# A change to a kernel

A Trainium2 kernel in Tile for eight cores. Each change is traced through the code before it is run; then its result is given, and at the end why.

## The inputs

From the reference program:

~~~python
D_MODEL = 1024
BATCH = 1
SEQ = 2048
DEPTH = 1
CHUNK = 64
D_MIX = D_MODEL
HEAD_DIM = 64
N_HEADS_A = 8
N_HEADS_B = 8
D_A = N_HEADS_A * HEAD_DIM
D_B = N_HEADS_B * HEAD_DIM
SG_BLOCK = 128
Q_BLOCK = 128
D_FF = 2816
CONV_W = 3
EPS = 1e-6
D_IN = 2 * D_A + 3 * D_B + N_HEADS_B
kernel_name = "hymba_gmlp_fox_convffn"
_drawn_inputs = setup_float32
def setup_float32(seed: int = 0) -> dict:
    key = jax.random.key(0)
    ks = jax.random.split(key, 14)
    L = DEPTH
    nrm = jax.random.normal
    return {
        "x": nrm(ks[0], (BATCH, SEQ, D_MODEL), jnp.float32),
        "norm_mix_g": 1.0 + 0.02 * nrm(ks[1], (L, D_MODEL), jnp.float32),
        "w_in": nrm(ks[2], (L, D_MODEL, D_IN), jnp.float32) * D_MODEL ** -0.5,
        "f_bias": 3.0 + 0.5 * nrm(ks[3], (L, N_HEADS_B), jnp.float32),
        "sg_ln_g": 1.0 + 0.02 * nrm(ks[4], (L, N_HEADS_A, HEAD_DIM), jnp.float32),
        "sg_w": nrm(ks[5], (L, N_HEADS_A, SG_BLOCK, SG_BLOCK), jnp.float32) * SG_BLOCK ** -0.5,
        "sg_b": 1.0 + 0.1 * nrm(ks[6], (L, N_HEADS_A, SG_BLOCK), jnp.float32),
        "w_out": nrm(ks[7], (L, D_MIX, D_MODEL), jnp.float32) * D_MIX ** -0.5,
        "norm_ffn_g": 1.0 + 0.02 * nrm(ks[8], (L, D_MODEL), jnp.float32),
        "w_up": nrm(ks[9], (L, D_MODEL, 2 * D_FF), jnp.float32) * D_MODEL ** -0.5,
        "w_conv": nrm(ks[10], (L, CONV_W, 2 * D_FF), jnp.float32) * CONV_W ** -0.5,
        "b_conv": 0.02 * nrm(ks[11], (L, 2 * D_FF), jnp.float32),
        "w_down": nrm(ks[12], (L, D_FF, D_MODEL), jnp.float32) * D_FF ** -0.5,
        "norm_final_g": 1.0 + 0.02 * nrm(ks[13], (D_MODEL,), jnp.float32),
    }
def setup_float32(seed=0):
    import zlib
    import numpy as np
    out = dict(_drawn_inputs(seed))
    spreads = {}
    factors = {'norm_mix_g': 3.347,
     'sg_ln_g': 7.966,
     'norm_ffn_g': 12.255,
     'b_conv': 24.799,
     'norm_final_g': 20.645,
     'sg_b': 2.865}
    for name, (base, spread) in spreads.items():
        noise = np.random.default_rng([zlib.crc32(name.encode()), seed]).standard_normal(out[name].shape)
        drawn = base * np.exp(spread * noise) if base else spread * noise
        out[name] = __import__('jax').numpy.asarray(drawn.astype(out[name].dtype))
    for name, factor in factors.items():
        out[name] = (out[name] * factor).astype(out[name].dtype)
    return out
def setup_inputs():
    return {k: jnp.asarray(v).astype(jnp.bfloat16) for k, v in setup_float32(0).items()}
~~~

## The kernel

This version passes the check below. Parts that the changes do not touch are left out, as marked.

~~~python
import numpy as np
import concourse.bass as bass
from concourse import mybir
from concourse.kernels.custom_comms.operand import get_peer_info
from concourse.libnrt import PhysicalAddress, logical_to_physical_core_id
BF = mybir.dt.bfloat16
F32 = mybir.dt.float32
AF = mybir.ActivationFunctionType
ALU = mybir.AluOpType
AX = mybir.AxisListType
NEG = -1.0e30
EPS = 1e-6
GROUPS = [list(range(8))]
NJ = 22
def input_shard_spec():
    return {"x": (None, ("core_a", "core_b", "hbm"), None)}
def kernel(tc, ins, outs):
    ET = mybir.EngineType
    with tc.manual_schedule(engines={ET.PE, ET.Activation, ET.DVE, ET.SP}):
        _kernel(tc, ins, outs)
def _kernel(tc, ins, outs):
    nc = tc.nc
    out = outs[0]
    V, S, P, T = nc.vector, nc.scalar, nc.gpsimd, nc.tensor
    SYNC = mybir.DependencyInfo(mybir.DependencyClass.Sync, mybir.DependencyReason.DATA)
    def gate(dma, on):
        tc.add_manual_dep(dma.ins, on.ins.name, SYNC, reason="pace the weight loads")
    cpool_cm = tc.sbuf_pool(name="const", bufs=1)
    cpool = cpool_cm.__enter__()
    big_cm = tc.sbuf_pool(name="big", bufs=1)
    big = big_cm.__enter__()
    WO, LATE, X2 = 45056, 45056 + 16384, 45056 + 16384 + 24576
    xs = cpool.tile([128, 2, 1024], BF, name="xs")
    ident = cpool.tile([128, 128], BF, name="ident")
    mask_ts = cpool.tile([128, 128], BF, name="mask_ts")
    mask_st = cpool.tile([128, 128], BF, name="mask_st")
    w_out = big.tile([128, 8, 1024], BF, name="w_out", offset=WO)
    o_last = big.tile([128, 4, 7, 256], BF, name="o_last", offset=WO)
    w_up = [cpool.tile([128, 8, 2, 256], BF, name=f"w_up{c}") for c in range(8)]
    w_up += [big.tile([128, 8, 2, 256], BF, name=f"w_up{c}", offset=LATE + 8192 * (c - 8)) for c in range(8, 11)]
    x2 = big.tile([128, 2, 1024], F32, name="x2", offset=X2)
    prm_a = cpool.tile([128, 24], F32, name="prm_a")
    prm_b = cpool.tile([128, 88], F32, name="prm_b")
    prm_c = cpool.tile([128, 88], F32, name="prm_c")
    gfin = cpool.tile([128, 1024], BF, name="gfin")
    eps = cpool.tile([128, 1], F32, name="eps")
    mhalf = cpool.tile([128, 1], F32, name="mhalf")
    hm = [[cpool.tile([128, 4, 130], BF, name=f"hm{m}{h}") for h in range(2)] for m in range(2)]
    halo_s = cpool.tile([128, 16], BF, name="halo_s")
    halo_r = cpool.tile([128, 9, 16], BF, name="halo_r")
    w_vf = big.tile([128, 8, 520], BF, name="w_vf", offset=0)
    w_qk = [big.tile([128, 8, 512], BF, name=f"w_qk{w}", offset=8320 + 8192 * w) for w in range(2)]
    w_ua = [big.tile([128, 8, 512], BF, name=f"w_ua{w}", offset=8320 + 16384 + 8192 * w) for w in range(2)]
    PT = [big.tile([128, n * 512], BF, name=f"PT{n}", offset=o)
          for n, o in ((1, 31744), (2, 29696), (3, 26624), (4, 35840), (5, 21504), (6, 15360), (7, 8192), (8, 0))]
    w_dn = [big.tile([128, 2, 1024], BF, name=f"w_dn{c}", offset=4096 * c) for c in range(11)]
    r8 = lambda ap: ap.rearrange("(k p) -> k p", p=128)
    prm_in_a = cpool.tile([24, 128], BF, name="prm_in_a")
    fb = cpool.tile([128, 8], BF, name="fb")
# ... lines 60 to 72 left out
    def bank(b, name, dt=F32, n=1):
        turn["n"] += 1
        return pp.tile([128, (512 if dt == F32 else 1024) * n], dt, name=f"{name}_{turn['n']}", offset=2048 * b)
    with tc.sbuf_pool(name="st1", bufs=1) as sp:
        def ps_1(name, dt=F32):
            turn["A"] += 1
            return bank((turn["A"] - 1) % turn["mod"], name, dt)
        def ps_2(name, dt=F32):
            turn["B"] += 1
            return bank(3 + 2 * ((turn["B"] - 1) % 2), name, dt, 2)
        def ps_t(name, dt=F32):
            return bank(7, name, dt)
        prm_in_b = sp.tile([88, 128], BF, name="prm_in_b")
        prm_in_c = sp.tile([88, 128], BF, name="prm_in_c")
        sel = sp.tile([128, 2], F32, name="sel")
        ones = sp.tile([128, 128], F32, name="ones")
        negtri = sp.tile([128, 128], F32, name="negtri")
        negone = sp.tile([128, 128], F32, name="negone")
        lng = big.tile([128, 512], BF, name="lng", offset=LATE + 20544)
        sgw = big.tile([128, 8, 128], BF, name="sgw", offset=LATE + 21568)
        S.preload_act_table_set("natural_log_exp_and_others")
        warm = sp.tile([128, 512], BF, name="warm")
# ... lines 95 to 102 left out
        P.dma_start(out=sel[:], in_=nc.inline_tensor(sel_np, name="sel_tab")[:, :])
        P.affine_select(out=ident[:], in_=ones[:], pattern=[[-1, 128]], compare_op=ALU.is_equal, fill=0.0, base=0,
                        channel_multiplier=1)
        P.affine_select(out=negtri[:], in_=negone[:], pattern=[[1, 128]], compare_op=ALU.is_ge, fill=0.0, base=0,
                        channel_multiplier=-1)
        wps0 = ps_t("warm_ps")
        def warm_up(n):
            for _ in range(n):
                T.matmul(wps0[:, 0:512], lhsT=warm[:, 0:128], rhs=warm[:], start=True, stop=True)
# ... lines 112 to 117 left out
        qT = big.tile([128, 2048], BF, name="qT", offset=LATE)
        kT = big.tile([128, 2048], BF, name="kT", offset=LATE + 4096)
        vr = big.tile([128, 16, 65], BF, name="vr", offset=LATE + 8192)
        q_snd = big.tile([64, 8, 256], BF, name="q_snd", offset=LATE + 10272)
        k_snd = big.tile([64, 8, 256], BF, name="k_snd", offset=LATE + 14368)
        c_snd = sp.tile([24, 256], BF, name="c_snd")
        v_snd = big.tile([128, 8, 2, 65], BF, name="v_snd", offset=LATE + 18464)
# ... lines 125 to 131 left out
        zeros = sp.tile([128, 128], BF, name="zeros")
# ... lines 133 to 135 left out
        P.affine_select(out=mask_ts[:], in_=zeros[:], pattern=[[-1, 128]], compare_op=ALU.is_ge, fill=NEG, base=0,
                        channel_multiplier=1)
        P.affine_select(out=mask_st[:], in_=zeros[:], pattern=[[1, 128]], compare_op=ALU.is_ge, fill=NEG, base=0,
                        channel_multiplier=-1)
        P.dma_start(out=sgw[:], in_=ins["sg_w"][0].rearrange("h t s -> t h s"))
        P.dma_start(out=prm_in_a[8:16, :], in_=r8(ins["norm_ffn_g"][0]))
        P.dma_start(out=prm_in_a[16:24, :], in_=ins["sg_b"][0])
        junk = sp.tile([128, 1024], BF, name="junk")
        ss = sp.tile([128, 2], F32, name="ss")
        rs = sp.tile([128, 2], F32, name="rs")
        xn = sp.tile([128, 2, 1024], BF, name="xn")
        hT = sp.tile([128, 8, 256], BF, name="hT")
        tpa = ps_1("tpa", BF)
        T.transpose(tpa[:, 0:8], prm_in_a[0:8, :], ident[0:8, 0:8])
        S.activation(out=junk[:], in_=xs[:, 0, :], func=AF.Square, accum_out=ss[:, 0:1])
        V.tensor_tensor_reduce(out=xn[:, 1, :], in0=xs[:, 1, :], in1=xs[:, 1, :], scale=1.0, scalar=0.0, op0=ALU.mult,
                               op1=ALU.add, accum_out=ss[:, 1:2])
        S.activation(out=rs[:], in_=ss[:], func=AF.Ln, bias=eps[:], scale=1.0 / 1024)
        S.activation(out=rs[:], in_=rs[:], func=AF.Exp, scale=-0.5)
# ... lines 155 to 163 left out
        V.tensor_copy(out=prm_a[:, 0:8], in_=tpa[:, 0:8])
# ... lines 165 to 173 left out
        ls = sp.tile([128, 2, 8], F32, name="ls")
        fa = sp.tile([128, 2, 8], F32, name="fa")
        fe = sp.tile([128, 2, 8], F32, name="fe")
# ... lines 177 to 185 left out
        V.tensor_tensor(out=fa[:], in0=fps[:, 0:16].rearrange("p (m h) -> p m h", m=2),
                        in1=fb[:].unsqueeze(1).to_broadcast([128, 2, 8]), op=ALU.add)
        S.activation(out=fe[:], in_=fa[:], func=AF.Abs)
        S.activation(out=fe[:], in_=fe[:], func=AF.Exp, scale=-1.0)
        S.activation(out=fe[:], in_=fe[:], func=AF.Ln, bias=1.0)
        V.scalar_tensor_tensor(out=ls[:], in0=fa[:], scalar=0.0, in1=fe[:], op0=ALU.min, op1=ALU.subtract)
        ls3 = sp.tile([128, 2, 8, 3], F32, name="ls3")
# ... lines 193 to 200 left out
        ch = sp.tile([24, 256], BF, name="ch")
        cm = sp.tile([24, 256], BF, name="cm")
        r1 = sp.tile([24, 256], F32, name="r1")
        def decay():
            cps = ps_1("cps")
            l0 = ls3[:, 0].rearrange("p h a -> p (h a)")
            l1 = ls3[:, 1].rearrange("p h a -> p (h a)")
            T.matmul(cps[0:24, 0:128], lhsT=l0, rhs=negtri[:], start=True, stop=True)
            T.matmul(cps[0:24, 128:256], lhsT=l0, rhs=negone[:], start=True, stop=False)
            T.matmul(cps[0:24, 128:256], lhsT=l1, rhs=negtri[:], start=False, stop=True)
            V.tensor_copy(out=ch[:], in_=cps[0:24, 0:256])
            V.scalar_tensor_tensor(out=r1[:], in0=ch[:], scalar=sel[0:24, 0:1], in1=cps[0:24, 0:256], op0=ALU.mult, op1=ALU.add)
            V.tensor_copy(out=cm[:], in_=r1[:])
            V.scalar_tensor_tensor(out=c_snd[:], in0=cm[:], scalar=sel[0:24, 1:2], in1=r1[:], op0=ALU.mult, op1=ALU.add)
        for w, snd in ((0, q_snd), (1, k_snd)):
            scl = 0.125 if w == 0 else 1.0
            for cp in range(2):
# ... lines 218 to 223 left out
                for e in range(2):
# ... lines 225 to 228 left out
                    else:
                        V.tensor_scalar(out=dst, in0=src, scalar1=scl, scalar2=None, op0=ALU.mult)
                if w == 0 and cp == 0:
                    decay()
# ... lines 233 to 246 left out
        nmz = sp.tile([128, 16, 98], BF, name="nmz")
        P.memset(nmz[:].rearrange("p i c -> p (i c)").bitcast(F32), 0.0)
        u = sp.tile([128, 2, 512], BF, name="u")
        va = big.tile([128, 2, 512], F32, name="va", offset=X2)
        cen = big.tile([128, 2, 512], F32, name="cen", offset=X2 + 4096)
        vn = sp.tile([128, 2, 512], BF, name="vn")
        ua_ps = {}
        def ua(half, dst, m, k0=0, k1=8):
            if k0 == 0:
                ua_ps[half, m] = ps_2("uaps")
            ps = ua_ps[half, m]
            for k in range(k0, k1):
                T.matmul(ps[:, 0:512], lhsT=hT[:, k, m * 128:(m + 1) * 128], rhs=w_ua[half][:, k, :],
                         start=(k == 0), stop=(k == 7))
            if k1 == 8:
                S.activation(out=dst[:, m, :], in_=ps[:, 0:512], func=AF.Gelu)
        hv = lambda t: t[:].rearrange("p m (h d) -> p (m h) d", d=64)
        mu = sp.tile([128, 16], F32, name="mu")
        var = sp.tile([128, 16], F32, name="var")
        wT = sp.tile([128, 8, 128], BF, name="wT")
        pre = sp.tile([128, 8], F32, name="pre")
        tot = sp.tile([128, 8], F32, name="tot")
        selr = sp.tile([128, 128], F32, name="selr")
        oh = sp.tile([128, 8], BF, name="oh")
        om = sp.tile([128, 8], BF, name="om")
        o1 = sp.tile([128, 8], F32, name="o1")
        ol2 = sp.tile([128, 8, 2], BF, name="ol2")
# ... lines 274 to 276 left out
        def offsets():
            V.tensor_copy(out=tot[64:70, :], in_=kT[64:70, :].rearrange("p (r t) -> p r t", r=8)[:, :, 255])
            V.tensor_tensor_scan(out=pre[64:70, 1:8], data0=ones[64:70, 0:7], data1=tot[64:70, 0:7], initial=0.0,
                                 op0=ALU.mult, op1=ALU.add)
            ops = ps_1("ops")
            T.matmul(ops[:, 0:8], lhsT=selr[64:70, :], rhs=pre[64:70, :], start=True, stop=True)
            r3 = slice(64, 67)
            V.tensor_copy(out=oh[r3, :], in_=ops[r3, 0:8])
            V.scalar_tensor_tensor(out=o1[r3, :], in0=oh[r3, :], scalar=sel[r3, 0:1], in1=ops[r3, 0:8], op0=ALU.mult, op1=ALU.add)
            V.tensor_copy(out=om[r3, :], in_=o1[r3, :])
            for e in range(2):
                V.scalar_tensor_tensor(out=ol2[r3, :, e], in0=om[r3, :], scalar=sel[r3, 1:2], in1=o1[r3, :],
                                       op0=ALU.mult, op1=ALU.add)
            V.tensor_copy(out=kT[r3, :].bitcast(F32).rearrange("p (r t) -> p r t", r=8),
                          in_=ol2[r3].rearrange("p r e -> p (r e)").bitcast(F32).unsqueeze(2).to_broadcast([3, 8, 128]))
        part = big.tile([128, 16, 32], F32, name="part", offset=33792)
        def head_sums(dst):
            src, w = hv(va), 32
            while w > 1:
                P.tensor_tensor(out=part[:, :, 0:w], in0=src[:, :, 0:w], in1=src[:, :, w:2 * w], op=ALU.add)
                src, w = part, w // 2
            P.tensor_tensor(out=dst[:], in0=part[:, :, 0], in1=part[:, :, 1], op=ALU.add)
        ua(1, va, 0)
        offsets()
        ua(1, va, 1)
        def sg_cen():
            head_sums(mu)
            P.tensor_scalar(out=mu[:], in0=mu[:], scalar1=1.0 / 64, scalar2=None, op0=ALU.mult)
            P.tensor_tensor(out=hv(cen), in0=hv(va), in1=mu[:].unsqueeze(2).to_broadcast([128, 16, 64]), op=ALU.subtract)
        def sg_sq():
            P.tensor_tensor(out=va[:], in0=cen[:], in1=cen[:], op=ALU.mult)
        def sg_gain(x):
            m, c = x // 2, slice(256 * (x % 2), 256 * (x % 2) + 256)
            P.tensor_tensor(out=cen[:, m, c], in0=cen[:, m, c], in1=lng[:, c], op=ALU.mult)
        def sg_var():
            head_sums(var)
        def sg_vn():
            S.activation(out=var[:], in_=var[:], func=AF.Ln, bias=eps[:], scale=1.0 / 64)
            S.activation(out=var[:], in_=var[:], func=AF.Exp, scale=-0.5)
            P.tensor_tensor(out=hv(vn), in0=hv(cen), in1=var[:].unsqueeze(2).to_broadcast([128, 16, 64]), op=ALU.mult)
        def sg_wT():
            tpw = ps_1("tpw", BF)
            for h in range(8):
                T.transpose(tpw[:, h * 128:(h + 1) * 128], sgw[:, h, :], ident[:])
            V.tensor_copy(out=wT[:].rearrange("p h t -> p (h t)"), in_=tpw[:])
            P.memset(wT[64:128, :, 0:64], 0.0)
        def conv_prm():
            tpb = ps_1("tpb", BF)
            T.transpose(tpb[:, 0:88], prm_in_b[:], ident[0:88, 0:88])
            T.transpose(tpb[:, 128:216], prm_in_c[:], ident[0:88, 0:88])
            T.transpose(tpb[:, 256:280], prm_in_a[:], ident[0:24, 0:24])
            V.tensor_copy(out=prm_a[:, 8:24], in_=tpb[:, 264:280])
            V.tensor_copy(out=prm_b[:], in_=tpb[:, 0:88])
            V.tensor_copy(out=prm_c[:], in_=tpb[:, 128:216])
        o_snd = sp.tile([128, 16, 64], BF, name="o_snd")
        reduces = []
        pm_of, ov_of, rec_of, p2_of = {}, {}, {}, {}
        def p1_chunk(g, i, b0, b1):
            if g not in pm_of:
                pm_of[g] = sp.tile([128, 2, 4], F32, name="pm", tag="pm", bufs=3)
            ps = ps_1("p1")
            n = (b1 - b0) * 128
            diag = b1 == i + 1
            T.matmul(ps[:, 0:n], lhsT=qT[:, i * 128:(i + 1) * 128], rhs=kT[:, b0 * 128:b1 * 128], start=True, stop=not diag)
            if diag:
                T.matmul(ps[:, n - 128:n], lhsT=ident[:], rhs=mask_ts[:], start=False, stop=True)
            r = V.tensor_reduce(out=pm_of[g][:, i % 2, b0 // 4:b0 // 4 + 1], in_=ps[:, 0:n], axis=AX.X, op=ALU.max)
            reduces.append((n, r))
        def p1_max(g):
            V.tensor_reduce(out=nmz[:, 2 * g:2 * g + 2, 96], in_=pm_of[g][:, :, 0:g // 2 + 1], axis=AX.X, op=ALU.max)
        def rowmax(g):
            tr = ps_1("tr")
            for il in range(2):
                T.matmul(tr[0:97, il * 128:il * 128 + 128], lhsT=nmz[:, 2 * g + il, 0:97], rhs=ident[:], start=True, stop=True)
            V.tensor_copy(out=qT[96:97, g * 256:(g + 1) * 256], in_=tr[96:97, 0:256])
        def p2_half(g, c, h, x):
            if h == 0:
                p2_of[g, c] = bank(3 + 2 * x, "p2", n=2)
            ps = p2_of[g, c]
            pt = PT[g]
            q0 = g * 256
            n = 512 * h
            for b in range(4 * c + 2 * h, 4 * c + 2 * h + 2):
                diag = b >= 2 * g
                w = 128 if b == 2 * g + 1 else 256
                T.matmul(ps[:, n:n + w], lhsT=kT[:, b * 128:(b + 1) * 128], rhs=qT[:, q0 + 256 - w:q0 + 256],
                         start=True, stop=not diag)
                if diag:
                    T.matmul(ps[:, n:n + 128], lhsT=ident[:], rhs=mask_st[:], start=False, stop=True)
                n += w
            if h == 1 or 4 * c + 2 == 2 * g + 2:
                S.activation(out=pt[:, c * 1024:c * 1024 + n], in_=ps[:, 0:n], func=AF.Exp)
                return n
            return 0
        in_t = lambda g: g > 3 or g in (0, 2)
        def pv_part(g, il, b0, b1):
            pt = PT[g]
            if g not in ov_of:
                ov_of[g] = bank(7 if in_t(g) else 2, "ov")
                if g == 3:
                    turn["mod"] = 2
            ov = ov_of[g]
            i = 2 * g + il
            for b in range(b0, b1):
                o0 = b * 256 + (il * 128 if b < 2 * g + 1 else 0)
                T.matmul(ov[:, il * 65:il * 65 + 65], lhsT=pt[:, o0:o0 + 128], rhs=vr[:, b, :], start=(b == 0), stop=(b == i))
        def pv_rec(g):
            rec_of[g] = sp.tile([128, 2], F32, name="rec", tag="rec", bufs=2)
            V.reciprocal(out=rec_of[g][:], in_=ov_of[g][:, 0:130].rearrange("p (i d) -> p i d", i=2)[:, :, 64])
        def pv_norm(g):
            V.tensor_tensor(out=o_snd[:, 2 * g:2 * g + 2, :],
                            in0=ov_of[g][:, 0:130].rearrange("p (i d) -> p i d", i=2)[:, :, 0:64],
                            in1=rec_of[g][:].unsqueeze(2).to_broadcast([128, 2, 64]), op=ALU.mult)
        def attention(extra):
            p1 = [(g, i, b0, min(b0 + 4, i + 1)) for g in range(7, -1, -1) for i in (2 * g, 2 * g + 1) for b0 in range(0, i + 1, 4)]
# ... lines 392 to 395 left out
            a_free, b_free = [0.0, 0.0, 0.0], [0.0, 0.0]
            ready_q, ready_p, normed, ov_at, later = {}, {}, {8: 0.0}, {}, []
            left = lambda lst, g: sum(1 for x in lst if x[0] == g)
            hop = 110
            INF = 1e12
# ... lines 401 to 403 left out
            while p1 or p2 or pv:
                cand = []
                if p1:
                    cand.append((min(a_free) + hop, 1))
                if trq:
                    cand.append((max(trq[0][1], min(a_free) + hop), 0))
                if p2:
                    g, c, h = p2[0]
                    if h:
                        t = 0.0
                    elif g in ready_q:
                        t = max(ready_q[g], min(b_free) + hop)
                    else:
                        t = INF
                    cand.append((t, 3))
                if pv:
                    g = pv[0][0]
                    if g not in ready_p or (g <= 3 and p1):
                        t = INF
                    elif g > 3:
                        t = max(ready_p[g], normed[g + 1]) if g + 1 in normed else INF
                    else:
                        t = max([ready_p[g]] + [normed[x] for x in (g + 2,) if x in normed and x < 8]) if g == 3 or g + 2 in normed else INF
                        if g == 3 and g not in ov_at:
                            t = max(t, a_free[2] + hop)
                    cand.append((t, 2))
                now = [k for t, k in cand if t <= pe]
                if now:
                    k = min(now, key=lambda k: {0: 0, 1: 1, 2: 3, 3: 2 if act < pe + 250 else 4}[k])
                else:
                    t, k = min(cand + [(x[0], 9) for x in later])
                    assert t < INF
                    pe0, pe = pe, max(pe, t)
                for it in sorted([x for x in later if x[0] <= pe], key=lambda x: x[0]):
                    later.remove(it)
                    it[1](it[0])
                if not now and len(mixed) == 3 and fill and turn["mod"] == 2:
                    while fill and pe0 + 263 <= t + 100:
                        fill.pop(0)()
                        pe0 += 263
                    pe = max(pe, pe0)
                if k == 9:
                    continue
                if k == 0:
                    g, _ = trq.pop(0)
                    rowmax(g)
                    pe += 132
# ... lines 451 to 453 left out
                elif k == 1:
                    g, i, b0, b1 = p1.pop(0)
                    n = (b1 - b0) * 128
                    pe += n * 0.52 + (66 if b1 == i + 1 else 0)
                    x = a_free.index(min(a_free))
                    dve = max(dve, pe + hop) + 67 + 1.042 * n
                    a_free[x] = dve
                    p1_chunk(g, i, b0, b1)
                    lf = left(p1, g)
                    if not lf:
                        p1_max(g)
                        dve += 80
                        def mix(t, x):
                            nonlocal pe, dve
                            extra["mix", x]()
                            mixed.append(x)
                            pe = max(pe, t) + (270 if x < 2 else 540)
                            dve = max(dve, pe + hop) + (1100 if x < 2 else 700)
                            if x < 2:
                                later.append((dve + (hop if x else -500), lambda t: mix(t, x + 1)))
                        trq.append((g, dve + hop))
                        if g == 0:
                            later.append((dve + hop, lambda t: mix(t, 0)))
                    if (g, lf) in extra:
                        tp, ta, td = extra[g, lf]()
# ... lines 479 to 483 left out
                elif k == 3:
                    g, c, h = p2.pop(0)
                    if h == 0:
                        bx = b_free.index(min(b_free))
                        b_free[bx] = INF
                    n = p2_half(g, c, h, bx)
                    pe += (2 * 133) if 4 * c + 2 * h < 2 * g else 4 * 66 + 66
                    if n:
                        act = max(act, pe + hop) + 52 + n / 1.2
                        b_free[bx] = act
                    if not left(p2, g):
                        ready_p[g] = act + hop
                else:
                    g, il, b0, b1 = pv.pop(0)
                    if g == 3:
                        ov_at[g] = 2
                        a_free[2] = INF
                    pv_part(g, il, b0, b1)
                    pe += (b1 - b0) * 34
                    if not left(pv, g):
                        def rec(t, g=g):
                            nonlocal dve
                            pv_rec(g)
                            dve = max(dve, t) + 77
                            later.append((dve + hop, lambda t, g=g: norm(t, g)))
                        def norm(t, g):
                            nonlocal dve
                            pv_norm(g)
                            dve = max(dve, t) + 205
                            normed[g] = dve + hop
                        later.append((pe + hop, rec))
            while later:
                it = min(later, key=lambda x: x[0])
# ... lines 517 to 520 left out
        outa = sp.tile([128, 2, 512], BF, name="outa")
        mix_s = sp.tile([128, 2, 4, 128], BF, name="mix_s")
        mix_o = [sp.tile([128, 4, 128], BF, name=f"mix_o{m}") for m in range(2)]
        wps = {}
        def proj(m, nn, k0, k1):
            c = slice(nn * 512, nn * 512 + 512)
            for k in range(k0, k1):
                T.matmul(wps[m, nn][:], lhsT=mix_s[:, m, k, :] if k < 4 else mix_o[m][:, k - 4, :], rhs=w_out[:, k, c],
                         start=False, stop=(k == 7))
        def pre(m, nn, k):
            if k < 0:
                if (m, nn) == (1, 0):
                    load_early()
                wps[m, nn] = bank((3, 0)[m] + nn, "wps")
                T.matmul(wps[m, nn][:], lhsT=ident[:], rhs=xs[:, m, nn * 512:nn * 512 + 512], start=True, stop=False)
            else:
                proj(m, nn, k, k + 1)
        def sg_mix(hh):
            mx = ps_1("mx")
            for h in range(4):
                T.matmul(mx[:, h * 128:(h + 1) * 128], lhsT=wT[:, 4 * hh + h, :],
                         rhs=vn[:, :, 64 * (4 * hh + h):64 * (4 * hh + h) + 64], start=True, stop=True)
            for h4 in range(4):
                h = 4 * hh + h4
                V.scalar_tensor_tensor(
                    out=outa[:, :, 64 * h:64 * h + 64], in0=mx[:, h4 * 128:(h4 + 1) * 128].rearrange("p (m d) -> p m d", m=2),
                    scalar=prm_a[:, 16 + h:17 + h], in1=u[:, :, 64 * h:64 * h + 64], op0=ALU.add, op1=ALU.mult)
        def sg_out():
            tp = ps_1("tpo", BF)
            for m in range(2):
                for k in range(4):
                    T.transpose(tp[:, m * 512 + k * 128:m * 512 + (k + 1) * 128], outa[:, m, k * 128:(k + 1) * 128], ident[:])
            for m in range(2):
                V.tensor_copy(out=mix_s[:, m].rearrange("p k t -> p (k t)"), in_=tp[:, m * 512:m * 512 + 512])
        def ex(f, pe_cost, act_cost, dve_cost=0):
            f()
            return pe_cost, act_cost, dve_cost
        def u_part(x):
            ua(0, u, x // 4, 2 * (x % 4), 2 * (x % 4) + 2)
            if x == 7:
                S.preload_act_table_set("natural_log_exp_and_others")
        extra = {(7, 7 - x): lambda x=x: ex(lambda: u_part(x), 530, (0, 0, 0, 478, 0, 0, 0, 478 + 1283)[x]) for x in range(8)}
        sg_cen()
        extra[6, 4] = lambda: ex(sg_sq, 0, 0)
        for x, at in enumerate(((6, 3), (6, 2), (6, 1), (6, 0))):
            extra[at] = lambda x=x: ex(lambda: sg_gain(x), 0, 0)
        extra[5, 4] = lambda: ex(sg_wT, 530, 0, 1130)
        extra[4, 2] = lambda: ex(conv_prm, 270, 0, 360)
# ... lines 569 to 575 left out
        wo = ins["w_out"][0].rearrange("(k p) c -> p k c", p=128)
        early = [(w_out[:, 2 * h:2 * h + 2, :], wo[:, 2 * h:2 * h + 2, :]) for h in range(2)]
        wb = ins["w_out"][0, 512:1024, :].rearrange("(j s e d) c -> e s d j c", s=2, e=2, d=64)
        early += [(w_out[64 * s2:64 * s2 + 64, 4 + 2 * e:6 + 2 * e, :], wb[e, s2]) for e in range(2) for s2 in range(2)]
        ups = [[(w_up[c][:, :, a, :], up_g[:, :, a, 256 * c:256 * c + 256]) for a in range(2)] for c in range(11)]
        n_early = 5
        for c in range(n_early):
            early += ups[c]
        def load_early():
            total = sum(cst for cst, _ in reduces)
            acc, marks = 0, []
            for cst, r in reduces:
                marks.append((acc / total, r))
                acc += cst
            for li, (dst, src) in enumerate(early):
                d = nc.sync.dma_start(out=dst, in_=src)
                gate(d, [r for f, r in marks if f <= 0.85 * li / len(early)][-1])
        extra["fill"] = [lambda nn=nn, k=k: pre(1, nn, k) for nn in range(2) for k in range(-1, 4)]
        attention(extra)
        S.preload_act_table_set("silu_and_others")
        o_rcv = sp.tile([128, 2, 8, 64], BF, name="o_rcv")
        with tc.collective(replica_groups=GROUPS, shared_outs=[o_rcv[:]], sems=1) as cc:
            (s_o,) = cc.sems
            n = cc.remote_dma_broadcast_einops(
                o_rcv[:], o_snd[:].rearrange("p (s m) d -> p s m d", s=8), remote_sem=s_o, rearrange="R p S m d -> S p m R d")
            cc.wait_inc(s_o, n, acquire=[o_rcv[:]])
        ss2 = [[sp.tile([128, 1], F32, name=f"ss2{m}{h}") for h in range(2)] for m in range(2)]
        rs2 = [sp.tile([128, 1], F32, name=f"rs2{m}") for m in range(2)]
        gffn = sp.tile([128, 512], BF, name="gffn")
        P.dma_start(out=gffn[:], in_=ins["norm_ffn_g"][0, 0:512].partition_broadcast(128))
        xm = [[big.tile([128, 512], BF, name=f"xm{m}{h}", offset=40960 + 1024 * (2 * m + h)) for h in range(2)] for m in range(2)]
        tph = {}
        def square(m, nn):
            S.activation(out=junk[:, 0:512], in_=wps[m, nn][:], func=AF.Square, scale=1.0 / 32, accum_out=ss2[m][nn][:])
            if nn == 0:
                P.tensor_scalar(out=ss2[m][0][:], in0=ss2[m][0][:], scalar1=EPS, scalar2=None, op0=ALU.add)
            else:
                P.tensor_tensor(out=ss2[m][0][:], in0=ss2[m][0][:], in1=ss2[m][1][:], op=ALU.add)
                P.tensor_tensor(out=rs2[m][:], in0=ss2[m][0][:], in1=mhalf[:, 0:1], op=ALU.pow)
        def normed(m):
            V.scalar_tensor_tensor(out=xm[m][0][:], in0=wps[m, 0][:], scalar=rs2[m][:, 0:1], in1=gffn[:], op0=ALU.mult, op1=ALU.mult)
            S.activation(out=xm[m][1][:], in_=wps[m, 1][:], func=AF.Copy, scale=rs2[m][:, 0:1])
        def flip(m):
            for h in range(2):
                tph[m, h] = bank(((5, 6), (2, 7))[m][h], "tph", BF)
                for k in range(4):
                    T.transpose(tph[m, h][:, k * 128:(k + 1) * 128], xm[m][h][:, k * 128:(k + 1) * 128], ident[:])
        def gained(m):
            S.copy(out=hm[m][0][:, :, 2:130], in_=tph[m, 0][:, 0:512].rearrange("p (k t) -> p k t", k=4))
            V.tensor_tensor(out=hm[m][1][:, :, 2:130], in0=tph[m, 1][:, 0:512].rearrange("p (k t) -> p k t", k=4),
                            in1=prm_a[:, 12:16].unsqueeze(2).to_broadcast([128, 4, 128]), op=ALU.mult)
        rest = [lambda nn=nn, k=k: pre(0, nn, k) for nn in range(2) for k in range(-1, 4)]
        rest.pop(0)()
        tpo = [bank((6, 5)[m], "tpo2", BF) for m in range(2)]
        for m in (1, 0):
            for k in range(4):
                T.transpose(tpo[m][:, k * 128:(k + 1) * 128], o_rcv[:, m, 2 * k:2 * k + 2, :].rearrange("p r d -> p (r d)"), ident[:])
        arrive = V.tensor_copy(out=mix_o[1][:].rearrange("p k t -> p (k t)"), in_=tpo[1][:, 0:512])
        S.copy(out=mix_o[0][:].rearrange("p k t -> p (k t)"), in_=tpo[0][:, 0:512])
        rest.pop(0)()
        rest.pop(0)()
        for nn in range(2):
            proj(1, nn, 4, 8)
        square(1, 0)
        square(1, 1)
        for f in rest[0:2]:
            f()
        proj(0, 0, 4, 8)
        square(0, 0)
        normed(1)
        for f in rest[2:]:
            f()
        flip(1)
        proj(0, 1, 4, 8)
        gained(1)
        square(0, 1)
        for nn in range(2):
            V.tensor_copy(out=x2[:, 1, nn * 512:nn * 512 + 512], in_=wps[1, nn][:])
        normed(0)
        for h in range(2):
            P.tensor_copy(out=halo_s[:, 8 * h:8 * h + 8].rearrange("p (k t) -> p k t", k=4), in_=hm[1][h][:, :, 128:130])
        with tc.collective(replica_groups=GROUPS, shared_outs=[halo_r[:]], sems=1) as cc:
            (s_h,) = cc.sems
            n = cc.remote_dma_broadcast_einops(halo_r[:, 1:9, :], halo_s[:], remote_sem=s_h, repeat="R p f -> S p R f")
            cc.wait_inc(s_h, n, acquire=[halo_r[:]])
        dns = [(w_dn[c][:], dn[:, 2 * c:2 * c + 2, :]) for c in range(11)]
        nc.sync.dma_start(out=gfin[:], in_=ins["norm_final_g"][:].partition_broadcast(128))
        late = dns[0:4]
        for c in range(n_early, 11):
            late += ups[c] + ([dns[c - 1]] if c - 1 >= 4 else [])
        late.append(dns[10])
        for li, (dst, src) in enumerate(late):
            d = nc.sync.dma_start(out=dst, in_=src)
            if li == 0:
                gate(d, arrive)
    pid = nc.vector.partition_id()
    pid_sp = nc.sync.partition_id()
    def to_first(cc, pieces):
        for arm in tc.SwitchCoreId([mybir.EngineType.Pool]):
            rank = arm.logical % 8
            core = lambda r: PhysicalAddress.from_phys(
                logical_to_physical_core_id(arm.logical - rank + r, arm.node_id_4), node_id=arm.node_id_4)
            if rank:
                info = get_peer_info(arm.pa, core(0))
                for sem, dst, src in pieces:
                    cc.remote_dma(dst[:, rank - 1, :], src, remote_sem=sem, pid=info.peer_pid,
                                  routing_id=info.peer_routing_id, dma_engine_mask=info.peer_dma_mask)
            else:
                total = sum(bin(get_peer_info(core(r), core(0)).peer_dma_mask).count("1") for r in range(1, 8))
                cc.wait_entry_barrier(synchronizes=[dst for _, dst, _ in pieces])
                for sem, dst, _ in pieces:
                    cc.wait_inc(sem, total, acquire=[dst])
    with tc.sbuf_pool(name="ffn", bufs=1, reuse_waits="tile") as fp:
        accs = {}
        ups_n = [0]
        acts = {}
        def up_mm(ps, m, j, a, c0, c1):
            for k in range(8):
                T.matmul(ps[:, c0:c1], lhsT=w_up[j // 2][:, k, a, (j % 2) * 128:(j % 2) * 128 + 128],
                         rhs=hm[m][k // 4][:, k % 4, c0:c1], start=(k == 0), stop=(k == 7))
        def up_all(m, j, c0):
            pss = []
            for a in range(2):
                ps = bank((2, 7, 0, 1)[ups_n[0] % 4], "up")
                ups_n[0] += 1
                pss.append(ps)
                up_mm(ps, m, j, a, c0, 130)
            return pss
        def up(m, j, pss, prev):
            zs = []
            if prev is not None:
                gate_up(*prev)
            for a in range(2):
                ps = pss[a]
                c = a * NJ + j
                y = fp.tile([128, 128], F32, name=f"y{a}", tag=f"y{a}", bufs=3)
                S.activation(out=y[:], in_=ps[:, 2:130], func=AF.Identity, bias=prm_c[:, 44 + c:45 + c], scale=prm_c[:, c:c + 1])
                V.scalar_tensor_tensor(out=y[:], in0=ps[:, 1:129], scalar=prm_b[:, 44 + c:45 + c], in1=y[:],
                                       op0=ALU.mult, op1=ALU.add)
                z = fp.tile([128, 128], BF if a else F32, name=f"z{a}", tag=f"z{a}", bufs=3)
                V.scalar_tensor_tensor(out=z[:], in0=ps[:, 0:128], scalar=prm_b[:, c:c + 1], in1=y[:], op0=ALU.mult, op1=ALU.add)
                zs.append(z)
            return zs
        def gate_up(m, j, zs):
            sg = fp.tile([128, 128], BF, name="sg", tag="sg", bufs=3)
            S.activation(out=sg[:], in_=zs[0][:], func=AF.Silu)
            at = fp.tile([128, 128], BF, name="at", tag="at", bufs=9)
            P.tensor_tensor(out=at[:], in0=sg[:], in1=zs[1][:], op=ALU.mult)
            acts[m, j] = at
        def down(m, j):
            for nn in range(2):
                if j == 0:
                    accs[m, nn] = bank((3, 5)[m] + nn, "acc")
                T.matmul(accs[m, nn][:], lhsT=acts[m, j][:], rhs=w_dn[j // 2][:, j % 2, nn * 512:(nn + 1) * 512],
                         start=(j == 0), stop=(j == NJ - 1))
        def finish(m):
            x3 = fp.tile([128, 1024], F32, name="x3", tag="x3", bufs=1)
            xg = fp.tile([128, 1024], F32, name="xg", tag="xg", bufs=1)
            jk = fp.tile([128, 1024], BF, name="jk", tag="jk", bufs=1)
            sf = fp.tile([128, 4], F32, name="sf", tag="sf", bufs=2)
            sm = fp.tile([128, 1], F32, name="sm", tag="sm", bufs=2)
            y = fp.tile([128, 1024], BF, name="yo", tag="yo", bufs=2)
            last = m == 0
            n = 2 if last else 4
            w = 1024 // n
            q = lambda i, w=256: slice(i * w, i * w + w)
            def add(i):
                V.tensor_tensor(out=x3[:, q(i, w)], in0=accs[m, i * w // 512][:, i * w % 512:i * w % 512 + w], in1=x2[:, m, q(i, w)], op=ALU.add)
            def square(i):
                S.activation(out=jk[:, q(i, w)], in_=x3[:, q(i, w)], func=AF.Square, scale=1.0 / 32, accum_out=sf[:, i:i + 1])
            def gain(i):
                P.tensor_tensor(out=xg[:, q(i)], in0=x3[:, q(i)], in1=gfin[:, q(i)], op=ALU.mult)
            def bias(i):
                P.tensor_scalar(out=sf[:, i:i + 1], in0=sf[:, i:i + 1], scalar1=EPS, scalar2=None, op0=ALU.add)
            def scale():
                for i in range(1, n):
                    P.tensor_tensor(out=sf[:, 0:1], in0=sf[:, 0:1], in1=sf[:, i:i + 1], op=ALU.add)
                P.tensor_tensor(out=sm[:], in0=sf[:, 0:1], in1=mhalf[:, 0:1], op=ALU.pow)
            def mul(i):
                if not last:
                    P.tensor_scalar(out=y[:, q(i)], in0=xg[:, q(i)], scalar1=sm[:, 0:1], scalar2=None, op0=ALU.mult)
                elif i < 2:
                    S.activation(out=y[:, q(i)], in_=xg[:, q(i)], func=AF.Copy, scale=sm[:, 0:1])
                else:
                    V.scalar_tensor_tensor(out=y[:, q(i)], in0=x3[:, q(i)], scalar=sm[:, 0:1], in1=gfin[:, q(i)],
                                           op0=ALU.mult, op1=ALU.mult)
            def send():
                o3 = out[0].rearrange("(r m p) c -> m p r c", m=2, p=128)[m]
                if last:
                    order = (0, 2, 1, 3)
                    to_first(fcc, [(fcc.sems[i], o_last[:, i], y[:, q(i)]) for i in order])
                    with tc.If(pid_sp == 0):
                        nc.sync.dma_start(out=o3[:, 0, :], in_=y[:])
                        for i in order:
                            nc.sync.dma_start(out=o3[:, 1:8, q(i)], in_=o_last[:, i])
                else:
                    to_first(fcc, [(fcc.sems[4], o_first[:], y[:])])
                    with tc.If(pid_sp == 0):
                        nc.sync.dma_start(out=o3[:, 0, :], in_=y[:])
                        nc.sync.dma_start(out=o3[:, 1:8, :], in_=o_first[:])
            f = lambda g, *i: lambda: [g(x) for x in i]
            if last:
                return [f(add, 0), f(square, 0), f(gain, 0, 1), f(bias, 0), f(add, 1), f(square, 1), scale, f(mul, 0, 2, 1, 3), send]
            pcs = [f(add, 0)] + [lambda i=i: (add(i), square(i - 1), gain(i - 1)) for i in range(1, 4)]
            return pcs + [lambda: (square(3), gain(3), bias(0)), scale] + [f(mul, i) for i in range(4)] + [send]
        def halo():
            for h in range(2):
                V.tensor_copy(out=hm[0][h][:, :, 0:2],
                              in_=halo_r[:, :, 8 * h:8 * h + 8].rearrange("p r f -> p r f")[:, bass.ds(pid, 1), :].rearrange("p r (k t) -> p (r k) t", k=4))
        def first_half():
            flip(0)
            gained(0)
            S.copy(out=hm[1][0][:, :, 0:2], in_=hm[0][0][:, :, 128:130])
            V.tensor_copy(out=hm[1][1][:, :, 0:2], in_=hm[0][1][:, :, 128:130])
        def keep(m, nn):
            S.copy(out=x2[:, m, nn * 512:nn * 512 + 512], in_=wps[m, nn][:])
        o_first = fp.tile([128, 7, 1024], BF, name="o_first")
        fcc_cm = tc.collective(replica_groups=GROUPS, shared_outs=[o_last[:], o_first[:]], sems=5)
        fcc = fcc_cm.__enter__()
        steps = [(m, j) for m in (1, 0) for j in range(NJ)]
        pend, done = [], False
        nd, prev = 0, None
        for x, (m, j) in enumerate(steps):
            if x == NJ - 6:
                halo()
            if x == 0:
                pss = [up_all(1, 0, 2), up_all(1, 1, 2)]
                first_half()
                for jj in range(2):
                    for a in range(2):
                        up_mm(pss[jj][a], 1, jj, a, 0, 2)
            zs = up(m, j, pss[x] if x < 2 else up_all(m, j, 0), prev)
            while nd <= x - 3 - x // 11:
                down(*steps[nd])
                nd += 1
            prev = (m, j, zs)
            if x < 2:
                keep(0, x)
            if nd >= NJ and not done:
                done = True
                pend = finish(1)
            if pend:
                pend.pop(0)()
        gate_up(*prev)
        while nd < len(steps):
            down(*steps[nd])
            nd += 1
        for f in finish(0):
            f()
        fcc_cm.__exit__(None, None, None)
    pp_cm.__exit__(None, None, None)
    big_cm.__exit__(None, None, None)
    cpool_cm.__exit__(None, None, None)
~~~

## The check

Each version is built for the chip and then run in the instruction-level simulator with its race detector on. The run must end, and the outputs must be finite and agree with the reference within bounds. A version can fail by a data race, a semaphore race, a deadlock, NaN or inf, wrong values, a read of memory that it has not written, or a refusal by the build. The simulator fills memory that was never written with NaN and refuses most reads of bytes that still belong to an earlier tile. Tile gives a tile its slot at its first write; tiles of one tag take their slots in the order in which the code first writes them, while other ready work may be reordered; a deadlock over slots is found when the kernel is built.

## Change 1, to the kernel above

~~~diff
--- before.py
+++ after.py
@@ -599,9 +599,9 @@
             n = cc.remote_dma_broadcast_einops(
                 o_rcv[:], o_snd[:].rearrange("p (s m) d -> p s m d", s=8), remote_sem=s_o, rearrange="R p S m d -> S p m R d")
             cc.wait_inc(s_o, n, acquire=[o_rcv[:]])
-        ss2 = [[sp.tile([128, 1], F32, name=f"ss2{m}{h}") for h in range(2)] for m in range(2)]
-        rs2 = [sp.tile([128, 1], F32, name=f"rs2{m}") for m in range(2)]
-        gffn = sp.tile([128, 512], BF, name="gffn")
+        ss2 = [[cpool.tile([128, 1], F32, name=f"ss2{m}{h}") for h in range(2)] for m in range(2)]
+        rs2 = [cpool.tile([128, 1], F32, name=f"rs2{m}") for m in range(2)]
+        gffn = cpool.tile([128, 512], BF, name="gffn")
         P.dma_start(out=gffn[:], in_=ins["norm_ffn_g"][0, 0:512].partition_broadcast(128))
         xm = [[big.tile([128, 512], BF, name=f"xm{m}{h}", offset=40960 + 1024 * (2 * m + h)) for h in range(2)] for m in range(2)]
         tph = {}
@@ -648,10 +648,9 @@
         flip(1)
         proj(0, 1, 4, 8)
         gained(1)
+        for nn in range(2):
+            S.copy(out=x2[:, 1, nn * 512:nn * 512 + 512], in_=wps[1, nn][:])
         square(0, 1)
-        for nn in range(2):
-            V.tensor_copy(out=x2[:, 1, nn * 512:nn * 512 + 512], in_=wps[1, nn][:])
-        normed(0)
         for h in range(2):
             P.tensor_copy(out=halo_s[:, 8 * h:8 * h + 8].rearrange("p (k t) -> p k t", k=4), in_=hm[1][h][:, :, 128:130])
         with tc.collective(replica_groups=GROUPS, shared_outs=[halo_r[:]], sems=1) as cc:
@@ -701,27 +700,41 @@
                 pss.append(ps)
                 up_mm(ps, m, j, a, c0, 130)
             return pss
-        def up(m, j, pss, prev):
-            zs = []
+        def last_tap(m, j, pss):
+            ys = []
+            for a in range(2):
+                c = a * NJ + j
+                y = fp.tile([128, 128], F32, name=f"y{a}", tag=f"y{a}", bufs=3)
+                S.activation(out=y[:], in_=pss[a][:, 2:130], func=AF.Identity, bias=prm_c[:, 44 + c:45 + c], scale=prm_c[:, c:c + 1])
+                ys.append(y)
+            return ys
+        def tap(a, j, ps, lo, y, z):
+            w = prm_b[:, 44 * lo + a * NJ + j:44 * lo + a * NJ + j + 1]
+            V.scalar_tensor_tensor(out=z[:], in0=ps[:, lo:lo + 128], scalar=w, in1=y[:], op0=ALU.mult, op1=ALU.add)
+        def linear_half(m, j, pss, ys, z0):
+            z = fp.tile([128, 128], BF, name="z1", tag="z1", bufs=3)
+            tap(1, j, pss[1], 0, ys[1], z)
+            return z
+        def conv(m, j, pss, ys, prev):
+            w1 = prm_b[:, 44 + NJ + j:45 + NJ + j]
+            t1 = fp.tile([128, 128], F32, name="t1", tag="t1", bufs=2)
+            S.activation(out=t1[:], in_=pss[1][:, 1:129], func=AF.Copy, scale=w1)
+            P.tensor_tensor(out=ys[1][:], in0=ys[1][:], in1=t1[:], op=ALU.add)
+            tap(0, j, pss[0], 1, ys[0], ys[0])
             if prev is not None:
                 gate_up(*prev)
-            for a in range(2):
-                ps = pss[a]
-                c = a * NJ + j
-                y = fp.tile([128, 128], F32, name=f"y{a}", tag=f"y{a}", bufs=3)
-                S.activation(out=y[:], in_=ps[:, 2:130], func=AF.Identity, bias=prm_c[:, 44 + c:45 + c], scale=prm_c[:, c:c + 1])
-                V.scalar_tensor_tensor(out=y[:], in0=ps[:, 1:129], scalar=prm_b[:, 44 + c:45 + c], in1=y[:],
-                                       op0=ALU.mult, op1=ALU.add)
-                z = fp.tile([128, 128], BF if a else F32, name=f"z{a}", tag=f"z{a}", bufs=3)
-                V.scalar_tensor_tensor(out=z[:], in0=ps[:, 0:128], scalar=prm_b[:, c:c + 1], in1=y[:], op0=ALU.mult, op1=ALU.add)
-                zs.append(z)
-            return zs
-        def gate_up(m, j, zs):
-            sg = fp.tile([128, 128], BF, name="sg", tag="sg", bufs=3)
-            S.activation(out=sg[:], in_=zs[0][:], func=AF.Silu)
+            z0 = fp.tile([128, 128], F32, name="z0", tag="z0", bufs=3)
+            tap(0, j, pss[0], 0, ys[0], z0)
+            return m, j, pss, ys, z0
+        def gate_up(m, j, pss, ys, z0):
+            z1 = linear_half(m, j, pss, ys, z0)
             at = fp.tile([128, 128], BF, name="at", tag="at", bufs=9)
-            P.tensor_tensor(out=at[:], in0=sg[:], in1=zs[1][:], op=ALU.mult)
+            P.tensor_tensor(out=at[:], in0=sgs.pop((m, j))[:], in1=z1[:], op=ALU.mult)
             acts[m, j] = at
+        sgs = {}
+        def silu(m, j, pss, ys, z0):
+            sgs[m, j] = fp.tile([128, 128], BF, name="sg", tag="sg", bufs=3)
+            S.activation(out=sgs[m, j][:], in_=z0[:], func=AF.Silu)
         def down(m, j):
             for nn in range(2):
                 if j == 0:
@@ -799,16 +812,23 @@
             if x == NJ - 6:
                 halo()
             if x == 0:
-                pss = [up_all(1, 0, 2), up_all(1, 1, 2)]
+                pss = [up_all(1, 0, 2)]
+                early = [last_tap(1, 0, pss[0])]
+                normed(0)
+                pss.append(up_all(1, 1, 2))
+                early.append(last_tap(1, 1, pss[1]))
                 first_half()
                 for jj in range(2):
                     for a in range(2):
                         up_mm(pss[jj][a], 1, jj, a, 0, 2)
-            zs = up(m, j, pss[x] if x < 2 else up_all(m, j, 0), prev)
+            ps2 = pss[x] if x < 2 else up_all(m, j, 0)
+            if prev is not None:
+                silu(*prev)
+            ys = early[x] if x < 2 else last_tap(m, j, ps2)
+            prev = conv(m, j, ps2, ys, prev)
             while nd <= x - 3 - x // 11:
                 down(*steps[nd])
                 nd += 1
-            prev = (m, j, zs)
             if x < 2:
                 keep(0, x)
             if nd >= NJ and not done:
@@ -816,6 +836,7 @@
                 pend = finish(1)
             if pend:
                 pend.pop(0)()
+        silu(*prev)
         gate_up(*prev)
         while nd < len(steps):
             down(*steps[nd])
~~~

### Trace

1. Hunks in order.
 - `ss2`, `rs2`, `gffn` move from pool `st1` to `const`.
 - The `x2[:, 1]` copies move from Vector to Scalar, ahead of `square(0, 1)`. `normed(0)` leaves the place just before the halo collective.
 - `up` and the old `gate_up` split into `last_tap`, `tap`, `linear_half`, `conv`, `gate_up` and `silu`. Tags are y0/y1 (3), new t1 (2, F32), z0/z1 (3), sg (3), at (9).
 - In the step loop at x == 0, `normed(0)` now follows `up_all(1, 0, 2)` and `last_tap(1, 0)`. From then on `silu(*prev)` precedes `last_tap`.
 - A trailing `silu(*prev)` precedes the final `gate_up`.

2. Do the moved statistics outlive their new readers? `normed(0)` reads `wps[0, 0]`, `wps[0, 1]`, `rs2[0]` and `gffn`. It now runs after `st1` has closed. The last two tiles live in `const`, which closes at the end; `gffn` is loaded by `P.dma_start(out=gffn[:]...` and `rs2[0]` is written in `square(0, 1)`. Banks 3 and 4 (`bank((3, 0)[m] + nn)`) next go to `accs[0, nn]`, first written at `down(0, 0)`, after `keep(0, x)`. Those operands are sound.

3. Does space still hold? Bytes per partition, `const`, printed tiles: xs 4096, three 128-wide tiles 768, w_up 65536, prm 800, gfin 2048, eps and mhalf 8, hm 4160, halos 320, prm_in_a 256, fb 16, and the moved tiles 1048; 79056 in all. `big` ends at 45056 + 16384 + 24576 + 8192 = 94208. `ffn`: y 3072, t1 1024, z0 1536, z1 768, sg 768, at 2304, x3 4096, xg 4096, jk 2048, yo 4096, o_first 14336, sf and sm 40; 38184. The sum is 211448 against about 208 KiB = 212992, per the Trainium skill's SBUF page. Small-tile padding adds a few hundred bytes, so the printed tiles fit with roughly 1 KiB. Any `const` tile in the omitted lines is not counted, so a small doubt remains.

4. Up-projection banks. Step 0 takes 2 and 7, step 1 takes 0 and 1, step 2 takes 2 and 7 again. The last reader of step 0's pair is `tap(1, j, pss[1], 0, ys[1], z)` inside `gate_up`, called from `conv` of step 1; `up_all` of step 2 comes later. In step 20 the readers of step 18 were issued in step 19. The same holds at step 43. For the first pair, banks 2 and 7 held `tph[1, h]`, read by `gained(1)`; banks 0 and 1 held `wps[1, nn]`, whose readers include the new `S.copy`, all earlier. Tile serializes the accesses of two engines to a bank within one tile, and a new tile on that bank waits for the release of the old one.

5. Tags. y0/y1: steps 0 and 1 fill two slots early and step 2 the third. Step 3 needs step 0's slot, whose last reader was `linear_half` in step 1. t1 is consumed within its step. z0 of step x is read by `silu` in step x+1. `sgs[m, j]` is written by `silu(*prev)` before `conv` pops it, and for (0, 21) by the trailing `silu`. These chains point backward.

6. Operands and values. `S.activation(... func=AF.Copy, scale=w1)` reads PSUM at 4-byte multiples into SBUF, legal for Scalar. The Pool add touches only SBUF. For a=1, `w1` is column 44 + 22 + j, equal to the old 44 + c, so each tap keeps its weight. Columns 0:2 of the first two pairs are written by `up_mm(..., 0, 2)` before `conv` reads them; the early `last_tap` reads only 2:130. Their `start=True` clears bits, not the data in columns 2:130, per the Trainium skill's PSUM page. No wrong value is found.

7. Moving `normed(0)` also moves the first write of `xm[0][0]` and `xm[0][1]`. Who else owns those bytes? `xm` sits at 40960 + 1024 * (2m + h), so `xm[0]` covers 40960..43008 and `xm[1]` covers 43008..45056. `w_dn[10]` is at 4096 * 10 = 40960, through 45056: exactly the same bytes. Its DMA is `late.append(dns[10])`, traced after the halo collective and before the `ffn` pool opens.

8. Earlier order: `normed(0)` wrote `xm[0]`, then the `dns[10]` DMA was traced, then `flip(0)` in `first_half` read `xm[0]`. That worked because `w_dn[10]` had to await the release of `xm[0]`, which depends on all accessors of it, `flip(0)` included. SP merely stalled on its last weight load.

9. New order: the `dns[10]` DMA is traced first. `xm[0]` has no slot yet, since a slot comes at the first write. The only claimant in those bytes that must go is `xm[1]`, released after `flip(1)`, which precedes the DMA in code (`w_ua` ended long before). So `w_dn[10]` takes 40960..45056.

10. Does `w_dn[10]` release before `normed(0)`? Its readers are `down(m, 20)` and `down(m, 21)` for both m, the last being `down(0, 21)` at the end. `normed(0)` writes through `V.scalar_tensor_tensor(out=xm[0][0]...` and `S.activation(out=xm[0][1]...`, and both must await that release. Tensor meets `flip(0)` in `first_half` at x == 0, before any `down`. The engines PE, Activation, DVE and SP are listed in `manual_schedule`, so `down` cannot pass `flip(0)`. The circle is: `xm[0]` awaits the release of `w_dn[10]`; that awaits `down(0, 21)`; that follows `flip(0)` on Tensor; that awaits `xm[0]`.

11. Could `normed(0)` claim the bytes before the SP DMA? Only if the DMA becomes ready later. The sole explicit gate on the late list is `if li == 0: gate(d, arrive)`, on the `mix_o[1]` copy. The other late destinations overlap attention-phase tiles already finished. `normed(0)` waits for `square(0, 1)`, the Pool `pow`, and on Scalar for `last_tap(1, 0)` behind eight matmuls per half of `up_all`. So the DMA is earlier in code and probably ready earlier. No edge forces the opposite; a schedule in which SP is held back until `normed(0)` would escape.

12. Remaining place: the collective's `halo_s` reads `hm[1]` columns 128:130, written in `gained(1)`, and `halo()` still runs at x == 16 after `gained(0)`; `hm[0]` columns 0:2 are first read at x == 22. That is closed.

13. Weighing: taps, tags, banks and lifetimes close, and space is tight but fits on printed lines. The fault met first is the overlap of `xm[0]` with `w_dn[10]`, whose first writes have swapped order, making a circular slot wait that the build would report. The forecast is a deadlock, with doubt left for the builder giving `xm[0]` its bytes first.

Verdict before the run: it deadlocks (chance of passing: 24 in 100).

### Result

The version deadlocked.

~~~text
concourse.bass_interp.DeadlockException: Deadlock detected!
Tile xm01_1094 (needed by I-1227, InstActivation from kernel.py::617) is waiting for a slot of tag 'offset=41984 bytes=1024 bufs=1 align_bytes=32' of pool 'big' (bufs=1); live tiles on the bytes of that tag's free slots: w_dn10_155.
Tile xm00_1093 (needed by I-1226, InstTensorScalarPtr from kernel.py::616) is waiting for a slot of tag 'offset=40960 bytes=1024 bufs=1 align_bytes=32' of pool 'big' (bufs=1); live tiles on the bytes of that tag's free slots: w_dn10_155.
If tiles on the same bytes must be live at the same time, give one of them other bytes, for example with offset= or a larger ring window.
Core 0, ins I-1247, InstActivation from kernel.py::708 deadlocked waiting for instruction I-1227, InstActivation from kernel.py::617 to start in instruction I-1247
Core 0, ins I-1249, InstActivation from kernel.py::708 deadlocked waiting for instruction I-1247, InstActivation from kernel.py::708 to start in instruction I-1249
Core 0, ins I-1251, InstMatmult from kernel.py::622 deadlocked waiting for instruction I-1226, InstTensorScalarPtr from kernel.py::616 to complete in instruction I-1251
Core 0, ins I-1252, InstMatmult from kernel.py::622 deadlocked waiting for instruction I-1226, InstTensorScalarPtr from kernel.py::616 to complete in instruction I-1252
Core 0, ins I-1252, InstMatmult from kernel.py::622 deadlocked waiting for instruction I-1251, InstMatmult from kernel.py::622 to start in instruction I-1252
Core 0, ins I-1253, InstMatmult from kernel.py::622 deadlocked waiting for instruction I-1251, InstMatmult from kernel.py::622 to start in instruction I-1253
Core 0, ins I-1254, InstMatmult from kernel.py::622 deadlocked waiting f
~~~

## Trying a fix

Steps 9 and 10 hold. `xm00_1093` and `xm01_1094`, needed by `normed(0)` at lines 616 and 617, wait for `w_dn10_155`; the line 622 transposes are `flip(0)`. The message is cut. The `dns[10]` load must be traced after `normed(0)` and `flip(0)`, keeping the new position of `normed(0)`.

~~~diff
--- before.py
+++ after.py
@@ -663,5 +663,4 @@
         for c in range(n_early, 11):
             late += ups[c] + ([dns[c - 1]] if c - 1 >= 4 else [])
-        late.append(dns[10])
         for li, (dst, src) in enumerate(late):
             d = nc.sync.dma_start(out=dst, in_=src)
@@ -819,4 +818,5 @@
                 early.append(last_tap(1, 1, pss[1]))
                 first_half()
+                nc.sync.dma_start(out=dns[10][0], in_=dns[10][1])
                 for jj in range(2):
                     for a in range(2):
~~~

The first write of `xm[0]` now precedes that of `w_dn[10]`, whose load waits only for `flip(0)`, before any `down`. It stays behind the other weight loads on SP and ahead of the output stores. No tile is added. Remaining risks are the 1048 bytes moved into `const`, reuse of `st1` bytes by the early taps, and a fault in the new tap chain that the deadlock hid. The traced chains close, so a pass is likely. Chance of passing: 86 in 100.

The patched version passed the check.

The pass confirms that the move of the `dns[10]` load ends the slot cycle, and that nothing the deadlock hid fails the check; the patched version was not run on a chip. It is a cure that keeps the whole change; before the change this load also waited for `flip(0)`. "waits only for `flip(0)`" is false: bytes 43008..45056 belong to `xm[1]`, so it also waits for `flip(1)`, which Tensor runs earlier. That the load "must be traced after `normed(0)` and `flip(0)`" is too strict: a place after the first writes in `normed(0)` is enough, and before the change the load was traced ahead of `flip(0)`.

## Why change 1 failed

The deciding rules are in the checker's description and in the message: a tile takes its slot at its first write, and tiles on the same bytes cannot be live together. Before the change `normed(0)` was traced ahead of `late.append(dns[10])`, so `xm[0]` held its bytes first and the load of `w_dn[10]` waited for their release after `flip(0)`.

On a chip. The build stops while the instructions are being ordered, so no program exists and nothing reaches a chip.

The trace in hindsight. The forecast was right. Step 7 found the shared bytes and step 10 closed the circle.

Recounted: `const` 79056, `big` 94208 and `ffn` 38184 give 211448, which is about 1,400 below the limit of about 212,800. The intervals 40960..43008 and 40960..45056 hold, as does the bank rotation 2, 7, 0, 1.

Step 11 is false in making the order depend on which instruction is ready first. Of tiles placed by offset that overlap, Tile keeps the first writes in program order, so holding SP back would not let `xm[0]` take the bytes first. The doubt that step 13 left for this was unfounded. Step 11 also errs on `w_up[5]` to `w_up[7]`, which are in `const` and overlap no attention tile. Step 5 names the right last reader for y1 only: the last reader of step 0's y0 is the tap that writes `z0`, in step 0 itself. That is earlier, so its closure stands. Step 3's doubt over omitted `const` tiles is settled by the patched version, which keeps the same tiles. Its pass also supports the closures of steps 2, 4, 5, 6 and 12.

To carry over. When a change moves the first write of a tile placed at a fixed offset, list every other tile on those bytes and check which is now written first. If another tile now comes first, check that none of its uses waits, by engine order or through data on other engines, for a use of the moved tile.
